# A change to a kernel

A Trainium2 kernel in Tile. Each change is traced through the code before it is run; then its result is given, and at the end why.

## The reference

~~~python
import math
import jax, jax.numpy as jnp
from jax import lax
import numpy as np
D_MODEL = 1024
BATCH = 1
SEQ = 2048
DEPTH = 1
D_MIX = D_MODEL
D_POOL = D_MIX // 2
D_SSM = D_MIX - D_POOL
POOL_WINDOWS = (2, 4, 8, 16)
N_POOL_GROUPS = len(POOL_WINDOWS)
POOL_GROUP = D_POOL // N_POOL_GROUPS
SSM_GROUP = 16
N_SSM_GROUPS = D_SSM // SSM_GROUP
SSM_STATE = 64
D_FF = -(-8 * D_MODEL // (3 * 256)) * 256
RMS_EPS = 1e-6
DT_MIN = 1e-3
DT_MAX = 1e-1
kernel_name = "hybrid_pool_s5_parallel_heads"
def rmsnorm(x, g):
    xf = x.astype(jnp.float32)
    y = xf * lax.rsqrt(jnp.mean(xf * xf, axis=-1, keepdims=True) + RMS_EPS)
    return y.astype(x.dtype) * g
def pool_mixer(u, w_pool, scale):
    b, l, _ = u.shape
    ug = u.astype(jnp.float32).reshape(b, l, N_POOL_GROUPS, POOL_GROUP)
    cs = jnp.cumsum(ug, axis=1)
    n_pos = jnp.arange(1, l + 1, dtype=jnp.float32)
    diffs = []
    for gi, w in enumerate(POOL_WINDOWS):
        c = cs[:, :, gi]
        lagged = jnp.pad(c, ((0, 0), (w, 0), (0, 0)))[:, :l]
        mean = (c - lagged) / jnp.minimum(n_pos, float(w))[None, :, None]
        diffs.append(mean - ug[:, :, gi])
    d = jnp.stack(diffs, axis=2)
    y = jnp.einsum('blgc,gcd->blgd', d, w_pool.astype(jnp.float32)).reshape(b, l, D_POOL)
    return (y * scale.astype(jnp.float32)).astype(u.dtype)
def _complex_affine_combine(e1, e2):
    a1r, a1i, b1r, b1i = e1
    a2r, a2i, b2r, b2i = e2
    ar = a2r * a1r - a2i * a1i
    ai = a2r * a1i + a2i * a1r
    br = a2r * b1r - a2i * b1i + b2r
    bi = a2r * b1i + a2i * b1r + b2i
    return ar, ai, br, bi
def ssm_mixer(u, lam_re, lam_im, log_dt, b_re, b_im, c_re, c_im, d_skip, w_glu, b_glu):
    f32 = jnp.float32
    bsz, l, _ = u.shape
    ug = u.astype(f32).reshape(bsz, l, N_SSM_GROUPS, SSM_GROUP)
    lr, li = lam_re.astype(f32), lam_im.astype(f32)
    dt = jnp.exp(log_dt.astype(f32))[:, None]
    mag = jnp.exp(lr * dt)
    abar_r = mag * jnp.cos(li * dt)
    abar_i = mag * jnp.sin(li * dt)
    den = lr * lr + li * li
    nr, ni = abar_r - 1.0, abar_i
    coef_r = (nr * lr + ni * li) / den
    coef_i = (ni * lr - nr * li) / den
    br, bi = b_re.astype(f32), b_im.astype(f32)
    bbar_r = coef_r[..., None] * br - coef_i[..., None] * bi
    bbar_i = coef_r[..., None] * bi + coef_i[..., None] * br
    bu_r = jnp.einsum('blgh,gph->blgp', ug, bbar_r)
    bu_i = jnp.einsum('blgh,gph->blgp', ug, bbar_i)
    a_r = jnp.broadcast_to(abar_r, (1, l, N_SSM_GROUPS, SSM_STATE))
    a_i = jnp.broadcast_to(abar_i, (1, l, N_SSM_GROUPS, SSM_STATE))
    _, _, s_r, s_i = lax.associative_scan(_complex_affine_combine, (a_r, a_i, bu_r, bu_i), axis=1)
    y = (jnp.einsum('blgp,ghp->blgh', s_r, c_re.astype(f32))
         - jnp.einsum('blgp,ghp->blgh', s_i, c_im.astype(f32))
         + d_skip.astype(f32) * ug).reshape(bsz, l, D_SSM)
    y = jax.nn.gelu(y)
    y = y * jax.nn.sigmoid(y @ w_glu.astype(f32) + b_glu.astype(f32))
    return y.astype(u.dtype)
def swiglu(h, w_gate, w_up, w_down):
    return (jax.nn.silu(h @ w_gate) * (h @ w_up)) @ w_down
def setup_inputs(seed: int = 0) -> dict:
    key = jax.random.key(seed)
    ks = jax.random.split(key, 24)
    f32 = jnp.float32
    nrm = lambda k, s, sc: jax.random.normal(k, s, f32) * sc
    res_scale = (2 * DEPTH) ** -0.5
    n_idx = jnp.arange(SSM_STATE, dtype=f32)
    lam_re = -0.5 + nrm(ks[5], (DEPTH, N_SSM_GROUPS, SSM_STATE), 0.01)
    lam_im = math.pi * n_idx[None, None, :] + nrm(ks[6], (DEPTH, N_SSM_GROUPS, SSM_STATE), 0.01)
    log_dt = jax.random.uniform(ks[7], (DEPTH, N_SSM_GROUPS), f32, math.log(DT_MIN), math.log(DT_MAX))
    return {
        "x": nrm(ks[0], (BATCH, SEQ, D_MODEL), 1.0),
        "norm_mix": 1.0 + nrm(ks[1], (DEPTH, D_MODEL), 0.02),
        "w_in": nrm(ks[2], (DEPTH, D_MODEL, D_MIX), D_MODEL ** -0.5),
        "w_pool": nrm(ks[3], (DEPTH, N_POOL_GROUPS, POOL_GROUP, POOL_GROUP), POOL_GROUP ** -0.5),
        "pool_scale": 1.0 + nrm(ks[4], (DEPTH, D_POOL), 0.02),
        "lam_re": lam_re,
        "lam_im": lam_im,
        "log_dt": log_dt,
        "b_re": nrm(ks[8], (DEPTH, N_SSM_GROUPS, SSM_STATE, SSM_GROUP), (2 * SSM_GROUP) ** -0.5),
        "b_im": nrm(ks[9], (DEPTH, N_SSM_GROUPS, SSM_STATE, SSM_GROUP), (2 * SSM_GROUP) ** -0.5),
        "c_re": nrm(ks[10], (DEPTH, N_SSM_GROUPS, SSM_GROUP, SSM_STATE), (2 * SSM_STATE) ** -0.5),
        "c_im": nrm(ks[11], (DEPTH, N_SSM_GROUPS, SSM_GROUP, SSM_STATE), (2 * SSM_STATE) ** -0.5),
        "d_skip": nrm(ks[12], (DEPTH, N_SSM_GROUPS, SSM_GROUP), 1.0),
        "w_glu": nrm(ks[13], (DEPTH, D_SSM, D_SSM), D_SSM ** -0.5),
        "b_glu": nrm(ks[14], (DEPTH, D_SSM), 0.01),
        "w_out": nrm(ks[15], (DEPTH, D_MIX, D_MODEL), D_MIX ** -0.5 * res_scale),
        "norm_ffn": 1.0 + nrm(ks[16], (DEPTH, D_MODEL), 0.02),
        "w_gate": nrm(ks[17], (DEPTH, D_MODEL, D_FF), D_MODEL ** -0.5),
        "w_up": nrm(ks[18], (DEPTH, D_MODEL, D_FF), D_MODEL ** -0.5),
        "w_down": nrm(ks[19], (DEPTH, D_FF, D_MODEL), D_FF ** -0.5 * res_scale),
        "norm_final": 1.0 + nrm(ks[20], (D_MODEL,), 0.02),
    }
def reference(x, norm_mix, w_in, w_pool, pool_scale, lam_re, lam_im, log_dt, b_re, b_im,
              c_re, c_im, d_skip, w_glu, b_glu, w_out, norm_ffn, w_gate, w_up, w_down,
              norm_final):
    h = x
    for i in range(DEPTH):
        u = rmsnorm(h, norm_mix[i]) @ w_in[i]
        u_pool, u_ssm = u[..., :D_POOL], u[..., D_POOL:]
        y_pool = pool_mixer(u_pool, w_pool[i], pool_scale[i])
        y_ssm = ssm_mixer(u_ssm, lam_re[i], lam_im[i], log_dt[i], b_re[i], b_im[i],
                          c_re[i], c_im[i], d_skip[i], w_glu[i], b_glu[i])
        h = h + jnp.concatenate([y_pool, y_ssm], axis=-1) @ w_out[i]
        h = h + swiglu(rmsnorm(h, norm_ffn[i]), w_gate[i], w_up[i], w_down[i])
    return rmsnorm(h, norm_final)
_drawn_inputs = setup_inputs
def setup_inputs(seed=0):
    import zlib
    import numpy as np
    out = dict(_drawn_inputs(seed))
    spreads = {}
    factors = {'norm_mix': 5.755,
     'pool_scale': 6.846,
     'lam_re': 64.0,
     'lam_im': 43.616,
     'log_dt': 44.56,
     'b_re': 61.28,
     'b_im': 62.256,
     'c_re': 62.248,
     'c_im': 61.488,
     'b_glu': 200.0,
     'norm_ffn': 16.771,
     'norm_final': 25.868}
    for name, (base, spread) in spreads.items():
        noise = np.random.default_rng([zlib.crc32(name.encode()), seed]).standard_normal(out[name].shape)
        drawn = base * np.exp(spread * noise) if base else spread * noise
        out[name] = __import__('jax').numpy.asarray(drawn.astype(out[name].dtype))
    for name, factor in factors.items():
        out[name] = (out[name] * factor).astype(out[name].dtype)
    return out
~~~

## The kernel

This version passes the check below. Parts that the changes do not touch are left out, as marked.

~~~python
import math
from collections import deque
from contextlib import ExitStack
import numpy as np
import concourse.bass as bass
import concourse.tile as tile
from concourse import mybir
from concourse._compat import with_exitstack
from concourse.masks import make_identity
F32 = mybir.dt.float32
F32R = mybir.dt.float32r
I32 = mybir.dt.int32
ALU = mybir.AluOpType
ACTF = mybir.ActivationFunctionType
MUL, ADD, SUB = ALU.mult, ALU.add, ALU.subtract
D = 1024
KD = D // 128
# ... lines 18 to 24 stand in the diff
        self.pool, self.free_ids, self.of = pool, deque(f"{tag}{i}" for i in range(n)), {}
        self.count = 0
    def __call__(self, shape, dt=F32):
# ... lines 28 to 34 left out
    def free(self, *ts):
        for t in ts:
            tag, _ = self.of.pop(id(t))
            self.free_ids.append(tag)
# ... lines 39 to 44 stand in the diff
    def _go(self, e, ap, a, b):
# ... lines 46 to 57 stand in the diff
        self.eng(e).tensor_tensor(out, a, b, op=op)
        self._cost(e, out)
    def ts(self, e, out, a, s0, s1, op0, op1=None):
        if op1 is None:
            self.eng(e).tensor_scalar(out, a, s0, None, op0=op0)
        else:
            self.eng(e).tensor_scalar(out, a, s0, s1, op0=op0, op1=op1)
        self._cost(e, out)
    def stt(self, e, out, a, s, b, op0, op1):
        self.eng(e).scalar_tensor_tensor(out=out, in0=a, scalar=s, in1=b, op0=op0, op1=op1)
        self._cost(e, out)
    def cp(self, e, out, a):
        self.eng(e).tensor_copy(out, a)
        self._cost(e, out)
    def act(self, out, a, func=ACTF.Copy, **kw):
        self.nc.scalar.activation(out=out, in_=a, func=func, **kw)
        self._go("a", out, 0.22, 0.83e-3)
# ... lines 75 to 84 stand in the diff
            s[0] = self.now if r is None else r
        except StopIteration:
            self.sides.remove(s)
    def poll(self):
# ... lines 89 to 94 stand in the diff
        n = 0
        while s in self.sides:
            self.poll()
            self.now += 0.25
            n += 1
            assert n < 4000, "a stream that cannot end"
    def until(self, cond):
        n = 0
        while not cond():
            self.poll()
            self.now += 0.25
            n += 1
            assert n < 4000, "a wait that cannot end"
    def run(self, gen):
# ... lines 109 to 111 left out
def hybrid_kernel(ctx: ExitStack, tc: tile.TileContext, x4, win, wpl, wglu, wout, wg, wu, wd, vecs, pinv,
                  prm, bep, bst, cst, dsk, out4):
    nc = tc.nc
    cpool = ctx.enter_context(tc.tile_pool(name="const", bufs=1))
    spool = ctx.enter_context(tc.tile_pool(name="slots", bufs=1))
    ppool = ctx.enter_context(tc.tile_pool(name="psum", bufs=1, space=bass.MemoryType.PSUM))
    dpool = ctx.enter_context(tc.tile_pool(name="dram", bufs=1, space=bass.MemoryType.DRAM))
    B, S, T = Slots(spool, "b", NB_), Slots(spool, "s", NS_), Slots(spool, "t", NT_)
    PS = Slots(ppool, "p", 8)
    fl = Flow(nc)
    tt, ts, stt, cp, act, mm = fl.tt, fl.ts, fl.stt, fl.cp, fl.act, fl.mm
    def bank():
        return PS([128, 512])
# ... lines 125 to 131 stand in the diff
    nwt = cpool.tile([128, 4, 4], F32, name="nwt")
    sgn = cpool.tile([128, 2], F32, name="sgn")
    psw = cpool.tile([128, 4], F32, name="psw")
    gmix, gffn, gfin = vec[:, 0:8], vec[:, 8:16], vec[:, 16:24]
    pscale, bglu = vec[:, 24:28], vec[:, 28:32]
# ... lines 137 to 140 left out
    def load(dst, src):
        nc.sync.dma_start(dst, src)
    def split(raw, hi, lo, g=None, e="v"):
        if g is None:
            act(hi, raw)
            tt(e, lo, raw, hi.bitcast(F32), SUB)
        else:
            act(hi, raw, scale=g)
            stt(e, lo, raw, g, hi.bitcast(F32), MUL, SUB)
    def sq_add(acc, src, first, e="g"):
        sq = S([128, 2, 512])
        act(sq, src, ACTF.Square)
        if first:
            return sq
        tt(e, acc, acc, sq, ADD)
        S.free(sq)
        return acc
    def rsqrt_cols(acc, idx, e="g"):
        s1 = T([128, 512])
        tt(e, s1, acc[:, 0, :], acc[:, 1, :], ADD)
        S.free(acc)
        yield max(fl.t["a"], fl.t[e]) + 0.5
        ps = bank()
        for j in range(4):
            mm(ps[:, j:j + 1], s1[:, j * 128:(j + 1) * 128], mean, True, True, 0.07)
        T.free(s1)
        a, y, h, hh = (nwt[:, i, :] for i in range(4))
        ts("v", a, ps[:, 0:4], EPS, None, ADD)
        PS.free(ps)
        ts("v", h.bitcast(I32), a.bitcast(I32), 1, None, ALU.logical_shift_right)
        ts("v", y.bitcast(I32), h.bitcast(I32), -1.0, float(0x5F3759DF), MUL, ADD)
        for i in range(3):
            tt("v", h, y, y, MUL)
            tt("v", h, h, a, MUL)
            ts("v", h, h, -0.5, 1.5, MUL, ADD)
            tt("v", rstd[:, idx, :] if i == 2 else y, y, h, MUL)
        yield fl.t["v"] + 1.5
    def rbank(idx):
        diag = T([128, 4, 128])
        for j in range(4):
            ts("v", diag[:, j, :], ident, rstd[:, idx, j:j + 1], None, MUL)
        yield fl.t["v"] + 0.3
        ps = bank()
        for j in range(4):
            mm(ps[:, j * 128:(j + 1) * 128], ones, diag[:, j, :], True, True, 0.22)
# ... lines 186 to 218 stand in the diff
        PS.free(ps)
        Rt[tb] = r
    def a_unit(key, tb, m, ps, last, after_q=None):
        hi, lo = whl[m]
        for q in range(4):
            xh, xl = xhl[key, tb, q]
            for i in range(2):
                k = 2 * q + i
                mm(ps, hi[:, k, :], xh[:, i, :], k == 0, False)
                mm(ps, hi[:, k, :], xl[:, i, :], False, False)
                mm(ps, lo[:, k, :], xh[:, i, :], False, k == 7)
            if last:
                S.free(*xhl.pop((key, tb, q)))
# ... lines 232 to 258 stand in the diff
        cur, prev = u, None
        for l in range(gi + 1):
            s = 1 << l
            yield from room(1, 3)
            nxt = S([128, 8, 128])
            hl = halo[:, gi, l, :]
            if s < 8:
                tt("g", nxt[:, s:8, :], cur[:, s:8, :], cur[:, 0:8 - s, :], ADD)
                tt("g", nxt[:, 0:s, 1:128], cur[:, 0:s, 1:128], cur[:, 8 - s:8, 0:127], ADD)
                tt("g", nxt[:, 0:s, 0], cur[:, 0:s, 0], hl[:, 8 - s:8], ADD)
            else:
                tt("g", nxt[:, :, 1:128], cur[:, :, 1:128], cur[:, :, 0:127], ADD)
                tt("g", nxt[:, :, 0], cur[:, :, 0], hl, ADD)
            if half == 0:
                cp("g", hl, cur[:, :, 127])
            if prev is not None:
                S.free(prev)
            cur = prev = nxt
            yield fl.t["g"] - 2.0
        if half == 0:
            tt("g", cur[:, :, 0:2], cur[:, :, 0:2], pin[:, gi], MUL)
        act(u, u, scale=float(w))
        tt("g", cur, cur, u, SUB)
# ... lines 282 to 306 stand in the diff
    def reduce_angle(a, n1):
        c1 = 6.28125
# ... lines 309 to 336 stand in the diff
        load(W[:, 0:3, :], prm)
        load(raw[:, 0:2], bep)
        bs = S([128, 2, 32, 16])
        load(bs, bst)
        cs_ = S([128, 2, 32, 16])
# ... lines 342 to 412 stand in the diff
        b_r, b_i = raw[:, 0], raw[:, 1]
        tt("g", raw[:, 2], cib, b_i, MUL)
        tt("g", bb[:, 0], crb, b_r, MUL)
        tt("g", bb[:, 0], bb[:, 0], raw[:, 2], SUB)
        tt("g", raw[:, 2], cib, b_r, MUL)
        tt("g", bb[:, 1], crb, b_i, MUL)
        tt("g", bb[:, 1], bb[:, 1], raw[:, 2], ADD)
# ... lines 420 to 435 stand in the diff
    def room(n, keep):
        while S.left() < n + keep:
            yield fl.now + 0.5
    def banks(n):
        while PS.left() < n + 2:
            yield fl.now + 0.5
    mats, tabs, made = {}, {}, set()
    def ssm_table(s, e, keep):
        yield from room(2, keep)
# ... lines 445 to 447 left out
        asn, acs = ss["asn"], ss["acs"]
        fs, fc = wide(asn[:, 0, q, :], 2, sh), wide(acs[:, 0, q, :], 2, sh)
# ... lines 450 to 462 left out
    def ssm_build(b, e, keep):
        yield from room(3, keep)
        pw, bb, bs, cs_ = ss["pw"], ss["bb"], ss["bs"], ss["cs"]
        Q = slice(4 * b, 4 * b + 4)
# ... lines 467 to 471 left out
        br, bi = wide(bb[:, 0, Q, :], 2, sh), wide(bb[:, 1, Q, :], 2, sh)
# ... lines 473 to 507 left out
        for h in range(2):
            ps = bank()
            for i in range(4):
                gg = 8 * b + 4 * h + i
                mm(ps[0:16, i * 128:i * 128 + 16], bs[:, 0, gg, :], cs_[:, 0, gg, :], True, True, 0.07)
                mm(ps[0:16, i * 128 + 16:(i + 1) * 128], bs[:, 0, gg, :],
# ... lines 514 to 516 left out
            tt("v", X[:, 4 * h:4 * h + 4, 0:16], pv[:, :, 0:16], ss["dd"][:, 8 * b + 4 * h:8 * b + 4 * h + 4, :], ADD)
# ... lines 518 to 520 left out
        for j in range(8):
            r = 7 - j
            load(T0[r * 16:(r + 1) * 16, :, 16 * j:128], X[:, :, 0:128 - 16 * j])
        S.free(X)
        mats[b] = (GT, CA, T0)
        yield fl.now + 3
    Ut = {}
    def ssm_load_u(b):
        while B.left() < 1:
            yield fl.now + 1.0
        U = B([128, 8, 256])
        v = us[b].rearrange("(g h) j a c -> j h g (a c)", h=16)
        for j in range(8):
            r = 7 - j
            load(U[r * 16:(r + 1) * 16], v[j])
        Ut[b] = U
        yield fl.now + 5
    def ssm_in(s):
        b, half = divmod(s, 2)
        while b not in mats or b not in Ut:
            yield fl.now + 0.5
        GT, U = mats[b][0], Ut[b]
        yield from banks(2)
        pr, pi = bank(), bank()
        for q in range(2):
            for ri, ps in ((0, pr), (1, pi)):
                for e in range(2):
                    mm(ps[64 * e:64 * e + 64, q * 256:(q + 1) * 256],
                       GT[:, 2 * half + q, ri, 64 * e:64 * e + 64], U[:, 4 * half + 2 * q + e, :], True, True, 0.22)
        vin[s] = (pr, pi)
        if half:
            S.free(GT)
    def ssm_out(s, st):
        b, half = divmod(s, 2)
        CA, T0 = mats[b][1:]
        U = Ut[b]
        for h in range(2):
            yield from banks(1)
            ps = bank()
            for i in range(2):
                g = 2 * h + i
                o = ps[:, i * 256:(i + 1) * 256]
                mm(o, T0[:, 4 * half + g, :], U[:, 4 * half + g, :], True, False, 0.44)
                mm(o, CA[:, 4 * half + g].rearrange("p l h -> p (l h)"), st[:, g, :], False, True, 0.44)
            act(U[:, 4 * half + 2 * h:4 * half + 2 * h + 2, :], ps.rearrange("p (g c) -> p g c", g=2),
                ACTF.Gelu_apprx_tanh)
            PS.free(ps)
            yield
        S.free(st)
        made.add(s)
        if half:
            mats.pop(b)
            S.free(CA, T0)
    vin = {}
    def ssm_lane(keep):
        for s in range(8):
            if s == 0:
                yield from ssm_in(0)
            while s not in tabs or s not in vin:
                yield fl.now + 0.5
            yield from room(3, keep)
            w, tmp, st = S([128, 2, 512]), S([128, 2, 512]), S([128, 4, 256])
            tab, rho = tabs[s], ss["rho"]
            pr, pi = vin.pop(s)
            c, sn = (tab[:, i].rearrange("p q c -> p (q c)") for i in range(2))
            tt("v", w[:, 0], pr, c, MUL)
            tt("v", tmp[:, 0], pi, sn, MUL)
            tt("v", w[:, 1], pi, c, MUL)
            tt("v", tmp[:, 1], pr, sn, MUL)
            PS.free(pr, pi)
            tt("v", w[:, 0], w[:, 0], tmp[:, 0], ADD)
# ... lines 592 to 607 stand in the diff
                tt("v", tmp[:, 1], w[:, 1 - i], sn, MUL)
# ... lines 609 to 617 stand in the diff
        v = ys[b].rearrange("(g h) j a c -> j h g (a c)", h=16)
        for j in range(8):
            load(v[j], U[j * 16:(j + 1) * 16])
        B.free(U)
    def ssm_tables(keep):
        for s in range(8):
            while len(tabs) > 2:
# ... lines 625 to 633 stand in the diff
            yield from ssm_build(b, e, keep)
        T.free(ss["bb"])
        S.free(ss["pw"], ss["bs"], ss["cs"])
    def ssm_io():
        for b in range(4):
            yield from ssm_load_u(b)
            if b:
                while not {2 * b - 2, 2 * b - 1} <= made:
                    yield fl.now + 0.5
                ssm_store(b - 1)
        while not {6, 7} <= made:
            yield fl.now + 0.5
# ... lines 646 to 655 stand in the diff
        while late and (late[0][0] in Rt or len(late) > n):
            tb = late[0][0]
            if tb not in Rt:
                fl.drain(st_side[tb])
            a1_out(*late.popleft())
    def a1_out(tb, mi, ps):
        st = T([128, 512])
        tt("v", st, ps, Rt[tb], MUL)
        PS.free(ps)
        load(us[mi][:, 4 * (tb % 2):4 * (tb % 2) + 4, tb // 2, :], st.rearrange("p (j c) -> p j c", j=4))
# ... lines 666 to 675 stand in the diff
           Rt[tb].rearrange("p (j c) -> p j c", j=4), MUL)
        PS.free(ps)
# ... lines 678 to 684 stand in the diff
            hooks.setdefault((tb, mi), []).append(lambda: f(*a))
# ... lines 686 to 692 stand in the diff
        for gi in range(4):
# ... lines 694 to 732 stand in the diff
        wr = {}
        def wo_load(m):
            wr[m] = S([128, 8, 128])
# ... lines 736 to 742 stand in the diff
                wo[m] = (S([128, 8, 128], F32R), S([128, 8, 128], F32R))
            split(raw, *wo[m][:2])
            S.free(raw)
        def gl_load(i):
            wr["g", i] = S([128, 2, 4, 128])
            for k in range(2):
                load(wr["g", i][:, k], wglu[2 * i + k])
        def gl_split(i):
            raw = wr.pop(("g", i))
            gl[i] = (S([128, 2, 4, 128], F32R), S([128, 2, 4, 128], F32R))
            split(raw, *gl[i])
            S.free(raw)
        yr, yh = {}, {}
        def y_load(tb, i):
            t = yr[tb, i] = S([128, 2, 512])
            for k in range(2):
                kk = 2 * i + k
# ... lines 760 to 773 left out
        def glu(tb):
            zh = {}
            for m in range(4):
                ps = bank()
                wh, wl = gl[m // 2]
# ... lines 779 to 798 left out
        def y_ssm(tb, keep=2):
# ... lines 800 to 808 left out
        def y_pool(tb, keep=2):
# ... lines 810 to 817 left out
        def h_in(tb, keep=2):
# ... lines 819 to 822 left out
        def w_part(tb, m, ks, ps):
            hi, lo = wo[m][:2]
# ... lines 825 to 839 left out
        def h2_make(idx, tb):
            ps = yield from rbank(idx)
            for q in range(4):
                hi, lo = S([128, 2, 512], F32R), S([128, 2, 512], F32R)
# ... lines 844 to 857 left out
        def h_store(tb):
            for q in range(4):
                load(hs[tb][q], ht[tb, q])
                S.free(ht.pop((tb, q)))
        def b_weights():
# ... lines 863 to 865 left out
            for n, t in enumerate(todo + [None]):
                if t is not None:
                    (ld, _), i = pick(t)
                    yield from room(1, 4)
                    ld(i)
# ... lines 871 to 877 stand in the diff
                    sp(i)
        for p in pool_sides[:4]:
            fl.drain(p)
        wprep = fl.side(b_weights())
        yp = fl.side(y_pool(0, 3))
        fl.drain(yp)
        early = []
        for m in range(5):
            fl.until(lambda: m in wo)
            early.append(bank())
            yield from w_part(0, m, range(4), early[m])
        for p in prep + ssm:
# ... lines 890 to 896 stand in the diff
        fl.drain(hin)
        fin = {}
        fr, fw = {}, {}
        def f_load(f, which):
            t = fr[f, which] = S([128, 1024])
            load(t, {"g": wg, "u": wu, "d": wd}[which][f])
        def f_split(f, which):
            raw = fr.pop((f, which))
            if which == "d":
                t = B([128, 2, 8, 128], F32R)
# ... lines 907 to 909 left out
            split(raw.rearrange("p (k c) -> p k c", k=8), *fw[f, which][:2])
# ... lines 911 to 917 left out
        for tb in range(4):
            nxt = []
            for m in range(8):
                if tb < 3:
# ... lines 922 to 925 left out
                    elif m == 5:
                        nxt.append(fl.side(h_in(tb + 1)))
# ... lines 928 to 933 left out
                fl.until(lambda: m in wo)
# ... lines 935 to 937 left out
                    ps, ks = bank(), range(8)
                yield from w_part(tb, m, ks, ps)
# ... lines 940 to 946 stand in the diff
            for n in nxt:
                fl.drain(n)
# ... lines 949 to 953 left out
        def gu_unit(f, tb, last):
            pg, pu = bank(), bank()
            for ps, which in ((pg, "g"), (pu, "u")):
                hi, lo = fw[f, which]
# ... lines 958 to 976 left out
        def down(g, tbs):
            for tb in tbs:
                for m in range(8):
                    ps = bank()
                    for i in range(2):
                        f = 2 * g + i
                        dh, dl = fw[f, "d"][:2]
# ... lines 984 to 1012 left out
        def ffn(hh, tbs, nxt):
# ... lines 1014 to 1066 left out
            if nxt:
                fl.drain(fin["h2", nxt[0]])
# ... lines 1069 to 1076 left out
        for s in list(fl.sides):
            fl.drain(s)
    with tc.manual_schedule():
# ... lines 1080 to 1083 left out
        nc.vector.memset(sgn[0:64, 0:1], 1.0)
        nc.vector.memset(sgn[64:128, 0:1], -1.0)
        nc.vector.memset(sgn[0:64, 1:2], -1.0)
        nc.vector.memset(sgn[64:128, 1:2], 1.0)
        fl.run(main())
def _layout(i):
    c = np.ascontiguousarray
# ... lines 1091 to 1098 stand in the diff
    def par(a):
        ep = a.reshape(16, 2, 64).transpose(1, 2, 0).reshape(128, 16)
        return np.concatenate([ep, np.concatenate([a.T, a.T], 0)], 1)
    ldt = np.broadcast_to(i["log_dt"][0][:, None], (32, 64))
    prm = np.stack([par(i["lam_re"][0]), par(i["lam_im"][0]), par(ldt)], 1)
    br, bi, cr, ci = i["b_re"][0], i["b_im"][0], i["c_re"][0], i["c_im"][0]
    ep = lambda a: a.reshape(16, 2, 64, 16).transpose(1, 2, 0, 3).reshape(128, 16, 16)
    bep = np.stack([ep(br), ep(bi)], 1)
    pb = lambda a: a.transpose(1, 0, 2)
    pc = lambda a: a.transpose(2, 0, 1)
    cat = np.concatenate
    bst = np.stack([cat([pb(br), pb(bi)], 0), cat([pb(bi), pb(br)], 0)], 1)
    cst = np.stack([cat([pc(cr), pc(ci)], 0), cat([pc(ci), pc(cr)], 0)], 1)
# ... lines 1112 to 1121 left out
def kernel(**inputs):
# ... lines 1123 to 1126 left out
    for name, a in _layout({n: np.asarray(a) for n, a in inputs.items()}).items():
        arrays[f"in_{name}_dram"] = a
        args.append(nc.dram_tensor(f"in_{name}_dram", a.shape, mybir.dt.from_np(a.dtype), kind="ExternalInput").ap())
# ... lines 1130 to 1134 left out
~~~

## The check

Each version is built for the chip and then run in the instruction-level simulator with its race detector on. The run must end, and the outputs must be finite and agree with the reference within bounds. A version can fail by a data race, a semaphore race, a deadlock, NaN or inf, wrong values, a read of memory that it has not written, or a refusal by the build. The simulator fills memory that was never written with NaN and refuses most reads of bytes that still belong to an earlier tile. Tile gives a tile its slot at its first write; tiles of one tag take their slots in the order in which the code first writes them, while other ready work may be reordered; a deadlock over slots is found when the kernel is built.

## Change 1, to the kernel above

~~~diff
--- before.py
+++ after.py
@@ -18,7 +18,7 @@
 FF = 2816
 NF = FF // 128
 EPS = 1e-6
-NB_, NS_, NT_ = 3, 44, 8
+NB_, NS_, NT_ = 2, 46, 8
 MAGIC = 12582912.0
 class Slots:
     def __init__(self, pool, tag, n):
@@ -39,6 +39,7 @@
     def left(self):
         return len(self.free_ids)
 class Flow:
+    BACK = 4.0
     def __init__(self, nc):
         self.nc, self.now, self.sides = nc, 0.0, []
         self.t = {"v": 0.0, "a": 0.0, "g": 0.0}
@@ -46,12 +47,12 @@
         n = 1
         for s in ap.shape[1:]:
             n *= s
-        self.t[e] = max(self.t[e], self.now) + a + b * n
+        self.t[e] = max(self.t[e], self.now) + max(a + b * n, 0.2)
     def eng(self, e):
         return {"v": self.nc.vector, "g": self.nc.gpsimd}[e]
     def _cost(self, e, out):
         if e == "v":
-            self._go("v", out, 0.08, 1.04e-3)
+            self._go("v", out, 0.11, 1.04e-3)
         else:
             self._go("g", out, 0.1, 2.17e-3)
     def tt(self, e, out, a, b, op):
@@ -75,10 +76,14 @@
     def mm(self, out, l, r, start, stop, us=0.217):
         self.nc.tensor.matmul(out, l, r, start=start, stop=stop)
         self.now += us
-    def side(self, gen):
-        s = [self.now, gen]
-        self.sides.append(s)
+    def side(self, gen, kind="v"):
+        s = [self.now, gen, kind]
+        self.sides.insert(0 if kind is None else len(self.sides), s)
         return s
+    def late(self, kind):
+        if kind == "v":
+            return max(self.t["v"], self.t["a"]) > self.now + self.BACK
+        return kind == "g" and self.t["g"] > self.now + 6.0
     def _step(self, s):
         try:
             r = next(s[1])
@@ -89,6 +94,8 @@
         for s in list(self.sides):
             n = 0
             while s in self.sides and s[0] <= self.now and n < 4:
+                if self.late(s[2]):
+                    break
                 self._step(s)
                 n += 1
     def drain(self, s):
@@ -125,7 +132,7 @@
     ident = cpool.tile([128, 128], F32, name="ident")
     ones = cpool.tile([128, 128], F32, name="ones")
     mean = cpool.tile([128, 1], F32, name="mean")
-    vec = cpool.tile([128, 32], F32, name="vec")
+    vec = cpool.tile([128, 64], F32, name="vec")
     pin = cpool.tile([128, 4, 8, 2], F32, name="pin")
     halo = cpool.tile([128, 4, 4, 8], F32, name="halo")
     rstd = cpool.tile([128, 12, 4], F32, name="rstd")
@@ -186,33 +193,39 @@
         T.free(diag)
         return ps
     xraw, xhl, whl = {}, {}, {}
+    def need(n):
+        fl.until(lambda: S.left() >= n)
     def x_load(key, tb, q):
+        need(1)
         xraw[key, tb, q] = S([128, 2, 512])
         load(xraw[key, tb, q], x4[tb][:, 2 * q:2 * q + 2, :])
     xacc = {}
     def x_split(key, tb, q):
         raw = xraw.pop((key, tb, q))
+        need(3)
         hi, lo = S([128, 2, 512], F32R), S([128, 2, 512], F32R)
         for i in range(2):
             g = gmix[:, 2 * q + i:2 * q + i + 1]
             split(raw[:, i, :], hi[:, i, :], lo[:, i, :], g)
         if key == 1:
-            xacc[tb] = sq_add(xacc.get(tb), raw, q == 0)
+            xacc[tb] = sq_add(xacc.get(tb), raw, q == 0, "v" if tb in (3, 0) else "g")
         S.free(raw)
         xhl[key, tb, q] = (hi, lo)
     wraw = {}
     def w_load(m):
+        need(1)
         wraw[m] = S([128, 8, 128])
         load(wraw[m], win[m])
     def w_split(m):
         raw = wraw.pop(m)
+        need(2)
         hi, lo = S([128, 8, 128], F32R), S([128, 8, 128], F32R)
         split(raw, hi, lo)
         S.free(raw)
         whl[m] = (hi, lo)
     Rt = {}
     def stats_x(tb):
-        yield from rsqrt_cols(xacc.pop(tb), tb)
+        yield from rsqrt_cols(xacc.pop(tb), tb, "v" if tb in (3, 0) else "g")
         ps = yield from rbank(tb)
         r = T([128, 512])
         act(r, ps)
@@ -232,27 +245,26 @@
                 if after_q:
                     after_q(q)
             yield
-    def phase_a(key, ms, nxt, unit_done, hooks):
-        for tb in range(4):
+    ORD = {1: (1, 2, 3, 0), 2: (0, 1, 2, 3)}
+    def phase_a(key, ms, unit_done, hooks):
+        for n in range(4):
+            tb = ORD[key][n]
             for mi, m in enumerate(ms):
                 last = mi == 3
-                if mi == 0 and key == 1 and tb == 0:
-                    st = None
-                for h in hooks.get((tb, mi), []):
+                for h in hooks.get((n, mi), []):
                     h()
-                if last and (tb < 3 or nxt is not None):
-                    kk, tn = (key, tb + 1) if tb < 3 else (nxt, 0)
-                    x_split(kk, tn, 0)
-                    def after(q, kk=kk, tn=tn):
+                after = None
+                if last and n < 3:
+                    tn = ORD[key][n + 1]
+                    x_split(key, tn, 0)
+                    def after(q, tn=tn):
                         if q < 3:
-                            x_split(kk, tn, q + 1)
-                else:
-                    after = None
+                            x_split(key, tn, q + 1)
                 ps = bank()
-                yield from a_unit(key, tb, m, ps, last, after)
-                unit_done(tb, mi, ps)
+                yield from a_unit(key, tb, m, ps, last and not (key == 1 and n == 3), after)
+                unit_done(n, tb, mi, ps)
     ut = {}
-    wplhl = {}
+    wplt = {}
     def pool_unit(gi, half):
         u = ut.pop((gi, half))
         w = 2 << gi
@@ -282,25 +294,18 @@
         S.free(u)
         d = cur
         yield fl.t["g"] + 0.3
-        yield from room(2, 3)
-        dh, dl = S([128, 8, 128], F32R), S([128, 8, 128], F32R)
-        split(d, dh, dl)
-        S.free(d)
-        yield max(fl.t["v"], fl.t["a"]) + 0.3
-        wh, wl = wplhl["h"], wplhl["l"]
         for jb in range(2):
             tb = 2 * half + jb
+            yield from banks(1)
             ps = bank()
-            a, b = dh[:, 4 * jb:4 * jb + 4, :], dl[:, 4 * jb:4 * jb + 4, :]
-            mm(ps, wh[:, gi, :], a, True, False)
-            mm(ps, wh[:, gi, :], b, False, False)
-            mm(ps, wl[:, gi, :], a, False, True)
+            mm(ps, wplt["w"][:, gi, :], d[:, 4 * jb:4 * jb + 4, :], True, True, 0.86)
             y = T([128, 512])
             act(y, ps, scale=psw[:, gi:gi + 1])
             PS.free(ps)
             load(yps[gi][tb], y)
             T.free(y)
-        S.free(dh, dl)
+            yield
+        S.free(d)
     ss = {}
     def wide(ap, axis, shape):
         return ap.unsqueeze(axis).to_broadcast(shape)
@@ -309,28 +314,36 @@
         r = 2 * math.pi - c1
         c2 = float(np.float32(round(r * 2 ** 20) / 2 ** 20))
         c3 = r - c2
-        ts("v", n1, a, 1.0 / (2 * math.pi), MAGIC, MUL, ADD)
-        ts("v", n1, n1, -MAGIC, None, ADD)
+        k = n1[1]
+        n1 = n1[0]
+        ts("g", n1, a, 1.0 / (2 * math.pi), MAGIC, MUL, ADD)
+        ts("g", n1, n1, -MAGIC, None, ADD)
         for c in (c1, c2, c3):
-            stt("v", a, n1, -c, a, MUL, ADD)
-        ts("v", a, a, 3.1415925, -3.1415925, ALU.min, ALU.max)
+            ts("g", k, n1, c, None, MUL)
+            tt("g", a, a, k, SUB)
+            yield
+        ts("g", a, a, 3.1415925, -3.1415925, ALU.min, ALU.max)
     def exp_poly(dst, src, n1, r, p):
-        ts("v", r, src, -87.0, 88.0, ALU.max, ALU.min)
-        ts("v", n1, r, 1.0 / math.log(2.0), MAGIC, MUL, ADD)
-        ts("v", n1, n1, -MAGIC, None, ADD)
+        ts("g", r, src, -87.0, 88.0, ALU.max, ALU.min)
+        ts("g", n1, r, 1.0 / math.log(2.0), MAGIC, MUL, ADD)
+        ts("g", n1, n1, -MAGIC, None, ADD)
         hi = 0.693359375
-        stt("v", r, n1, -hi, r, MUL, ADD)
-        stt("v", r, n1, -(math.log(2.0) - hi), r, MUL, ADD)
-        ts("v", dst.bitcast(I32), n1, 127.0, 8388608.0, ADD, MUL)
-        ts("v", p, r, 1.0 / 5040, None, MUL)
-        for k in range(6, 0, -1):
-            stt("v", p, p, 1.0 / math.factorial(k), r, ADD, MUL)
-        stt("v", dst, p, 1.0, dst, ADD, MUL)
+        for c in (hi, math.log(2.0) - hi):
+            ts("g", p, n1, c, None, MUL)
+            tt("g", r, r, p, SUB)
+        yield
+        ts("g", dst.bitcast(I32), n1, 127.0, 8388608.0, ADD, MUL)
+        ts("g", p, r, 1.0 / 5040, 1.0 / 720, MUL, ADD)
+        for k in range(5, -1, -1):
+            tt("g", p, p, r, MUL)
+            ts("g", p, p, 1.0 / math.factorial(k), None, ADD)
+            yield
+        tt("g", dst, p, dst, MUL)
     def sincos(a, sn, cs):
         act(sn, a, ACTF.Sin)
         act(cs, a, ACTF.Sin, scale=0.5)
-        tt("v", cs, cs, cs, MUL)
-        ts("v", cs, cs, -2.0, 1.0, MUL, ADD)
+        tt("g", cs, cs, cs, MUL)
+        ts("g", cs, cs, -2.0, 1.0, MUL, ADD)
     def ssm_params():
         W = S([128, 20, 48])
         raw = S([128, 4, 16, 16])
@@ -342,71 +355,71 @@
         load(cs_, cst)
         ds = cpool.tile([16, 32], F32, name="ds")
         load(ds, dsk)
-        yield fl.now + 8
+        yield fl.now + 5
         lr, li, ld = W[:, 0], W[:, 1], W[:, 2]
         dt, ex, n1, r, p = W[:, 3], W[:, 4:6], W[:, 6:8], W[:, 8:10], W[:, 10:12]
         f = lambda t: t.rearrange("p a b -> p (a b)")[:, 0:64]
-        exp_poly(dt, ld, n1[:, 0], r[:, 0], p[:, 0])
-        yield fl.t["v"] - 4
+        yield from exp_poly(dt, ld, n1[:, 0], r[:, 0], p[:, 0])
         a = f(ex)
         th = W[:, 12]
-        tt("v", a[:, 0:48], lr, dt, MUL)
-        ts("v", a[:, 48:64], a[:, 0:16], 8.0, None, MUL)
-        tt("v", th, li, dt, MUL)
+        tt("g", a[:, 0:48], lr, dt, MUL)
+        ts("g", a[:, 48:64], a[:, 0:16], 8.0, None, MUL)
+        tt("g", th, li, dt, MUL)
+        yield from reduce_angle(th, (n1[:, 0], n1[:, 1]))
+        ang_, asc = S([128, 2, 512]), S([128, 2, 2, 16, 16])
+        ang, an1 = ang_[:, 0], ang_[:, 1]
+        asn, acs = asc[:, 0], asc[:, 1]
+        fa = lambda t: t.rearrange("p a b c -> p (a b c)")
+        tt("g", ang.rearrange("p (a q i) -> p a q i", a=2, i=16),
+           th[:, 0:16].unsqueeze(1).unsqueeze(3).to_broadcast([128, 2, 16, 16]),
+           vec[:, 32:64].rearrange("p (a i) -> p a i", a=2).unsqueeze(2).to_broadcast([128, 2, 16, 16]), MUL)
+        an2 = S([128, 512])
+        yield from reduce_angle(ang, (an1, an2))
+        S.free(an2)
         e = f(W[:, 13:15])
-        exp_poly(e, a, f(n1), f(r), f(p))
-        reduce_angle(th, n1[:, 0])
-        yield fl.t["v"] - 4
-        ang_, asc = S([128, 2, 2, 16, 16]), S([128, 2, 2, 16, 16])
-        ang, an1, asn, acs = ang_[:, 0], ang_[:, 1], asc[:, 0], asc[:, 1]
-        for i in range(16):
-            ts("v", ang[:, 0, :, i], th[:, 0:16], 8.0 * i, None, MUL)
-            ts("v", ang[:, 1, :, i], th[:, 0:16], 128.0 * i, None, MUL)
-        yield fl.t["v"] - 4
-        fa = lambda t: t.rearrange("p a b c -> p (a b c)")
-        reduce_angle(fa(ang), fa(an1))
-        yield fl.t["v"] - 4
+        yield from exp_poly(e, a, f(n1), f(r), f(p))
         sn, cs = W[:, 15], W[:, 16]
         sincos(th, sn, cs)
-        sincos(fa(ang), fa(asn), fa(acs))
+        sincos(ang, fa(asn), fa(acs))
         S.free(ang_)
         pw = S([128, 2, 48, 9])
         pr, pi = pw[:, 0], pw[:, 1]
         nc.vector.memset(pr[:, :, 0], 1.0)
         nc.vector.memset(pi[:, :, 0], 0.0)
-        tt("v", pr[:, :, 1], e[:, 0:48], cs, MUL)
-        tt("v", pi[:, :, 1], e[:, 0:48], sn, MUL)
-        yield fl.t["v"] - 4
+        tt("g", pr[:, :, 1], e[:, 0:48], cs, MUL)
+        tt("g", pi[:, :, 1], e[:, 0:48], sn, MUL)
+        yield
         nr, den, t1, cr, ci = W[:, 3], W[:, 4], W[:, 5], W[:, 6], W[:, 7]
         ni = pi[:, :, 1]
-        ts("v", nr, pr[:, :, 1], -1.0, None, ADD)
-        tt("v", den, lr, lr, MUL)
-        tt("v", t1, li, li, MUL)
-        tt("v", den, den, t1, ADD)
+        ts("g", nr, pr[:, :, 1], -1.0, None, ADD)
+        tt("g", den, lr, lr, MUL)
+        tt("g", t1, li, li, MUL)
+        tt("g", den, den, t1, ADD)
         nc.vector.reciprocal(den, den)
-        tt("v", cr, nr, lr, MUL)
-        tt("v", t1, ni, li, MUL)
-        tt("v", cr, cr, t1, ADD)
-        tt("v", cr, cr, den, MUL)
-        tt("v", ci, ni, lr, MUL)
-        tt("v", t1, nr, li, MUL)
-        tt("v", ci, ci, t1, SUB)
-        tt("v", ci, ci, den, MUL)
-        yield fl.t["v"] - 4
+        tt("g", cr, nr, lr, MUL)
+        tt("g", t1, ni, li, MUL)
+        tt("g", cr, cr, t1, ADD)
+        tt("g", cr, cr, den, MUL)
+        yield
+        tt("g", ci, ni, lr, MUL)
+        tt("g", t1, nr, li, MUL)
+        tt("g", ci, ci, t1, SUB)
+        tt("g", ci, ci, den, MUL)
         tmp = S([128, 2, 48, 4])
         for n in (1, 2, 4):
             o, i_ = slice(n + 1, 2 * n + 1), slice(1, n + 1)
             sh = [128, 48, n]
             br, bi = wide(pr[:, :, n], 2, sh), wide(pi[:, :, n], 2, sh)
             t0, t1_ = tmp[:, 0, :, 0:n], tmp[:, 1, :, 0:n]
-            tt("v", t0, pr[:, :, i_], br, MUL)
-            tt("v", t1_, pi[:, :, i_], bi, MUL)
-            tt("v", pr[:, :, o], t0, t1_, SUB)
-            tt("v", t0, pr[:, :, i_], bi, MUL)
-            tt("v", t1_, pi[:, :, i_], br, MUL)
-            tt("v", pi[:, :, o], t0, t1_, ADD)
+            tt("g", t0, pr[:, :, i_], br, MUL)
+            tt("g", t1_, pi[:, :, i_], bi, MUL)
+            tt("g", pr[:, :, o], t0, t1_, SUB)
+            yield
+            tt("g", t0, pr[:, :, i_], bi, MUL)
+            tt("g", t1_, pi[:, :, i_], br, MUL)
+            tt("g", pi[:, :, o], t0, t1_, ADD)
+            yield
         S.free(tmp)
-        yield fl.t["v"] - 4
         sh = [128, 16, 16]
         crb, cib = wide(cr[:, 0:16], 2, sh), wide(ci[:, 0:16], 2, sh)
         bb = T([128, 2, 16, 16])
@@ -420,16 +433,16 @@
         S.free(raw)
         yield fl.t["g"] - 2
         sh = [128, 32, 16]
-        ts("v", ci[:, 16:48], ci[:, 16:48], sgn[:, 1:2], None, MUL)
+        ts("g", ci[:, 16:48], ci[:, 16:48], sgn[:, 1:2], None, MUL)
         tt("g", bs[:, 1], bs[:, 1], wide(ci[:, 16:48], 2, sh), MUL)
         tt("g", bs[:, 0], bs[:, 0], wide(cr[:, 16:48], 2, sh), MUL)
         tt("g", bs[:, 0], bs[:, 0], bs[:, 1], ADD)
-        ts("v", cs_[:, 0], cs_[:, 0], sgn[:, 0:1], None, MUL)
+        ts("g", cs_[:, 0], cs_[:, 0], sgn[:, 0:1], None, MUL)
         dd = bs[0:16, 1]
         cp("g", dd, wide(ds, 2, [16, 32, 16]))
         tt("g", dd, dd, ident[0:16, 0:16].unsqueeze(1).to_broadcast([16, 32, 16]), MUL)
         rho = cpool.tile([128, 16], F32, name="rho")
-        cp("v", rho, e[:, 48:64])
+        cp("g", rho, e[:, 48:64])
         S.free(W)
         ss.update(pw=pw, bb=bb, bs=bs, cs=cs_, dd=dd, rho=rho, asn=asn, acs=acs, asc=asc)
         yield max(fl.t["g"], fl.t["v"])
@@ -592,16 +605,16 @@
             tt("v", w[:, 1], w[:, 1], tmp[:, 1], SUB)
             nc.gpsimd.memset(st[:, :, 0], 0.0)
             if s < 7:
-                fl.side(ssm_in(s + 1))
-            yield fl.t["v"] - 2
+                fl.side(ssm_in(s + 1), None)
+            yield
             for i in range(2):
                 for q in range(2):
                     z = w[:, i, q * 256:(q + 1) * 256]
                     nc.vector.tensor_tensor_scan(
                         out=z, data0=rho[:, 2 * s + q:2 * s + q + 1].to_broadcast([128, 256]), data1=z,
                         initial=0.0, op0=MUL, op1=ADD)
-                    fl.t["v"] += 0.6
-            yield fl.t["v"] - 2
+                    fl.t["v"] += 0.66
+            yield
             f = lambda t, e: t[64 * e:64 * e + 64].rearrange("p (q c) -> p q c", q=2)[:, :, 0:255]
             for i in range(2):
                 tt("v", tmp[:, 0], w[:, i], c, MUL)
@@ -609,9 +622,9 @@
                 for e in range(2):
                     tt("v", st[64 * i:64 * i + 64, e::2, 1:256], f(tmp[:, 0], e), f(tmp[:, 1], e),
                        ADD if i else SUB)
-                yield fl.t["v"] - 2
+                yield
             S.free(w, tmp, tabs.pop(s))
-            o = fl.side(ssm_out(s, st))
+            o = fl.side(ssm_out(s, st), None)
             o[0] = fl.t["v"] + 0.5
     def ssm_store(b):
         U = Ut.pop(b)
@@ -625,9 +638,10 @@
                 yield fl.now + 0.5
             yield from ssm_table(s, "g", keep)
         S.free(ss["asc"])
-    def ssm_prep(e, keep, streams):
+    def ssm_prep(e, keep, prep):
         yield from ssm_params()
-        streams.append(fl.side(ssm_tables(keep)))
+        prep[0][2] = "v"
+        prep.append(fl.side(ssm_tables(keep), "g"))
         for b in range(4):
             while len(mats) > 1:
                 yield fl.now + 0.5
@@ -646,10 +660,10 @@
         yield fl.t["a"] + 0.3
         ssm_store(3)
     late = deque()
-    def a1_done(tb, mi, ps):
+    def a1_done(n, tb, mi, ps):
         late.append((tb, mi, ps))
         a1_flush(4)
-        if tb == 3:
+        if n == 3:
             S.free(*whl.pop(4 + mi))
             w_split(3 - mi)
     def a1_flush(n):
@@ -666,10 +680,11 @@
         T.free(st)
     st_side = {}
     pool_sides = []
-    def a2_done(tb, mi, ps):
+    def a2_done(n, tb, mi, ps):
         half, jb = divmod(tb, 2)
         gi = 3 - mi
         if jb == 0:
+            need(1)
             ut[gi, half] = S([128, 8, 128])
         u = ut[gi, half]
         tt("v", u[:, 4 * jb:4 * jb + 4, :], ps.rearrange("p (j c) -> p j c", j=4),
@@ -678,7 +693,7 @@
         if mi == 3:
             T.free(Rt.pop(tb))
         if jb == 1:
-            pool_sides.append(fl.side(pool_unit(gi, half)))
+            pool_sides.append(fl.side(pool_unit(gi, half), "g"))
     def main():
         hooks = {}
         def at(tb, mi, f, *a):
@@ -686,7 +701,7 @@
         w_load(4)
         load(vec, vecs)
         for q in range(4):
-            x_load(1, 0, q)
+            x_load(1, 1, q)
         for m in (5, 6, 7):
             w_load(m)
         load(pin, pinv)
@@ -694,39 +709,37 @@
             nc.gpsimd.tensor_scalar(psw[:, gi:gi + 1], pscale[:, gi:gi + 1], 0.5 / (1 << gi), None, op0=MUL)
         w_split(4)
         for q in range(4):
-            x_split(1, 0, q)
-        st_side[0] = fl.side(stats_x(0))
+            x_split(1, 1, q)
+        st_side[1] = fl.side(stats_x(1), None)
+        fl.now += 7.0
         w_split(5)
         at(0, 1, w_split, 6)
         at(0, 2, w_split, 7)
-        for tb in range(4):
-            kk, tn = (1, tb + 1) if tb < 3 else (2, 0)
-            for q in range(4):
-                at(tb, 1 if q < 2 else 2, x_load, kk, tn, q)
-            if tb:
-                hooks.setdefault((tb, 0), []).insert(0, lambda tb=tb: st_side.__setitem__(tb, fl.side(stats_x(tb))))
-        prep = []
-        at(0, 1, lambda: prep.append(fl.side(ssm_prep("v", 5, prep))))
+        for n in range(4):
+            if n < 3:
+                for q in range(4):
+                    at(n, 2 if q < 2 else 3, x_load, 1, ORD[1][n + 1], q)
+            if n:
+                tb = ORD[1][n]
+                hooks.setdefault((n, 0), []).insert(0, lambda tb=tb: st_side.__setitem__(tb, fl.side(stats_x(tb), None)))
+        prep, ssm = [], []
+        at(0, 1, lambda: prep.append(fl.side(ssm_prep("v", 5, prep), "g")))
         for i in range(4):
             at(3, i, w_load, 3 - i)
         def wpl_load():
-            wplhl["raw"] = S([128, 4, 128])
-            load(wplhl["raw"], wpl)
-        def wpl_split():
-            t = S([128, 2, 4, 128], F32R)
-            wplhl.update(h=t[:, 0], l=t[:, 1], t=t)
-            split(wplhl["raw"], t[:, 0], t[:, 1])
-            S.free(wplhl.pop("raw"))
+            wplt["w"] = T([128, 4, 128])
+            load(wplt["w"], wpl)
         at(3, 2, wpl_load)
-        at(3, 3, wpl_split)
-        yield from phase_a(1, (4, 5, 6, 7), 2, a1_done, hooks)
+        at(3, 3, lambda: ssm.extend([fl.side(ssm_io(), None), fl.side(ssm_lane(2))]))
+        yield from phase_a(1, (4, 5, 6, 7), a1_done, hooks)
         a1_flush(0)
-        ssm = [fl.side(ssm_io()), fl.side(ssm_lane(2))]
         hooks.clear()
+        for q in range(4):
+            xhl[2, 0, q] = xhl.pop((1, 0, q))
         for tb in range(3):
             for q in range(4):
-                at(tb, 1 if q < 2 else 2, x_load, 2, tb + 1, q)
-        yield from phase_a(2, (3, 2, 1, 0), None, a2_done, hooks)
+                at(tb, 2 if q < 2 else 3, x_load, 2, tb + 1, q)
+        yield from phase_a(2, (3, 2, 1, 0), a2_done, hooks)
         for m in range(4):
             S.free(*whl.pop(m))
         wo, gl = {}, {}
@@ -736,7 +749,7 @@
             load(wr[m], wout[m])
         def wo_split(m):
             raw = wr.pop(m)
-            if m > 4:
+            if m > 5:
                 t = B([128, 2, 8, 128], F32R)
                 wo[m] = (t[:, 0], t[:, 1], t)
             else:
@@ -871,7 +884,7 @@
                 if n:
                     (_, sp), i = pick(todo[n - 1])
                     yield fl.now + 1.5
-                    if i > 4:
+                    if i > 5:
                         while B.left() < 1:
                             yield fl.now + 0.5
                     yield from room(2, 3)
@@ -890,7 +903,7 @@
             fl.drain(p)
         for p in pool_sides:
             fl.drain(p)
-        S.free(wplhl.pop("t"))
+        T.free(wplt.pop("w"))
         ysm = fl.side(y_ssm(0))
         hin = fl.side(h_in(0))
         fl.drain(ysm)
@@ -940,7 +953,7 @@
                 w_done(tb, m, ps)
                 if tb == 3:
                     ws_ = wo.pop(m)
-                    S.free(*ws_) if m <= 4 else B.free(ws_[2])
+                    S.free(*ws_) if m <= 5 else B.free(ws_[2])
             for i in range(4):
                 S.free(*yh.pop((tb, i)))
             fin[tb] = fl.side(h_finish(tb))
@@ -1091,8 +1104,10 @@
     x = i["x"].reshape(2, 128, 2, 4, 8, 128).transpose(0, 2, 5, 4, 3, 1).reshape(4, 128, 8, 512)
     cols = lambda w, k: w.reshape(k, 128, -1, 128).transpose(2, 1, 0, 3)
     vec = lambda v: v.reshape(-1, 128).T
+    steps = np.arange(16, dtype=np.float32)
     vecs = np.concatenate([vec(i["norm_mix"][0]), vec(i["norm_ffn"][0]), vec(i["norm_final"]),
-                           vec(i["pool_scale"][0]), vec(i["b_glu"][0])], 1)
+                           vec(i["pool_scale"][0]), vec(i["b_glu"][0]),
+                           np.broadcast_to(np.concatenate([8.0 * steps, 128.0 * steps]), (128, 32))], 1)
     pos = (np.arange(8)[:, None] + 8 * np.arange(2)[None, :] + 1).astype(np.float32)
     pinv = np.stack([np.float32(2 << g) / np.minimum(pos, np.float32(2 << g)) for g in range(4)]).astype(np.float32)
     pinv = np.broadcast_to(pinv, (128, 4, 8, 2))
~~~

### Trace

**Step 1, the hunks in order.**
- `NB_, NS_` go from 3, 44 to 2, 46. `BACK`, the 0.2 floor in `_go`, the `kind` of a side and `late` alter the trace-time model.
- `vec` widens to 64 columns. `need` is added in `x_load`, `x_split`, `w_load`, `w_split`.
- `sq_add` and `stats_x` use "v" for tb 3 and 0. `phase_a` walks `ORD`, and the last x tiles of phase 1 are kept for phase 2.
- `pool_unit` uses one fp32 matmul from `wplt["w"]`, a T tile.
- `reduce_angle`, `exp_poly`, `sincos` and `ssm_params` move to Pool. The angle tables come from `vec[:, 32:64]`.
- The lane yields plainly, and `ssm_in` and `ssm_out` become kind None. `ssm_io` and `ssm_lane` start at hook (3, 3).
- `wo` moves to B for m > 5 only. `_layout` appends the steps.

**Step 2, space.** A b slot is 8·256·4 = 8192 bytes, an s slot 4096, a t slot 2048. Before: 24576 + 180224 + 16384 = 221184. After: 16384 + 188416 + 16384 = 221184. The printed constants are ident 512, ones 512, mean 4, vec 256, pin 256, halo 512, rstd 192, nwt 64, sgn 8, psw 16, ds 128, rho 64, which is 2524 bytes. The sum is 223708 against 229376 active bytes. The passing code already stood above the 208 KiB that the Trainium skill (SBUF) calls usable, so its builder did not reserve the full 16 KiB scratch; the growth is 128 bytes in `vec`. The sum leaves 5668 of the active bytes, less whatever scratch is reserved, and the lines left out are unchanged.

**Step 3, the new vec columns.** 8+8+8+4+4 = 32, then `8.0 * steps` and `128.0 * steps` give columns 32 to 63. `th[:, 0:16].unsqueeze(1).unsqueeze(3)` is [128,1,16,1]. The vec view is [128,2,16], then [128,2,1,16]. Both broadcast to [128,2,16,16], and for a = 1, q = 3, i = 5 the product is th[3]·640, as the removed loop gave. `load(vec, vecs)` is issued in `main` before `ssm_prep` starts, so the bytes are written first.

**Step 4, is `exp_poly` still the same polynomial?** p = r/5040 + 1/720. The loop k = 5..0 multiplies by r and adds 1/120, 1/24, 1/6, 1/2, 1, 1. Then `dst = p * dst`. The old form applied `(p + c) * r` and a final `(p + 1.0) * dst`; these are equal. The scratch rows n1, r, p (W 6 to 11) are clear of `a` (4, 5), `th` (12) and `e` (13, 14). With log_dt scaled to about -308..-102 the clamp at -87 yields a tiny dt, so Pool rounding has no weight here.

**Step 5, `reduce_angle`.** `n1` is a pair. For th it is W[:, 6] and W[:, 7], dead after the first `exp_poly`. For ang it is `an1 = ang_[:, 1]` and `an2`, freed only after `yield from` returns. `k = n1*c`, then `a - k`, equals the old fused term. All operands are in SBUF, so Pool can reach them. Pool-to-Pool reads stay in their own partitions here, and Tile places the semaphores.

**Step 6, the order of x.** n = 0: tb 1, loaded and split by the preamble, statistics in `st_side[1]`. Hooks (0,2) and (0,3) load tb 2 q 0,1 and q 2,3. Hooks run before `x_split(key, tn, 0)` at mi = 3, so the raw tiles exist. n = 1 leads to tb 3, n = 2 to tb 0. At n = 3 `last and not (...)` keeps `xhl[1, 0, q]`, and `main` renames it to `[2, 0, q]`. The scale `gmix` is the same for both keys, so the values match. Phase 2 then loads tb 1, 2, 3. `S.free(*whl.pop(4 + mi))` precedes `w_split(3 - mi)`, as before.

**Step 7, does `ssm_io` read `us[0]` before tb 0 is written there?** It now starts at hook (3,3), before `a1_flush(0)`. `ssm_load_u(0)` reads all of `us[0]`, including what `a1_out(0, 0, ps)` stores. That store is emitted only if `Rt[0]` exists when `a1_done` runs for mi = 2, because three or four waiting units do not force the drain. Let t0 be the start of (3,0). One unit is 24·0.217 = 5.2. The last x splits leave ScalarE at about t0+4.2 and VectorE near t0+4. `stats_x(0)` adds s1 and resumes near t0+5.2. The fifteen small operations at 0.2, with `w_split(3)` at 1.17, reach about t0+9, plus 1.5 is t0+10.4. The four diag operations and 0.3 give t0+12 to t0+13, and `Rt[0]` is set. The mi = 2 `a1_done` falls at about t0+16.8, counting the side's matmuls.

**Step 8, correction on that margin.** Kind "v" sides (builds) may add up to about 4 of VectorE backlog, which would use most of the margin. By n = 3, more than 60 later, `while len(mats) > 1` has probably stopped the builds at two. The order therefore holds by a few microseconds of model time, not by a guard. `us[1]` follows 5 later, under the same flush.

**Step 9, B with two slots.** U0 and U1 fill both. `ssm_store(0)` frees one and `ssm_load_u(2)` takes it without a yield; the same happens for 3. wo 6 and 7 wait on `B.left() < 1`. The early units use only wo 0..4, so no circle closes. The "d" weights' feeding lines in `ffn` are left out; nothing printed shows a third slot being needed.

**Step 10, T slots and PSUM.** At the peak: four Rt, bb, wpl, plus one or two short-lived tiles, so at most 8. `pool_unit` waits for `PS.left() >= 3`; five early banks leave exactly 3. `ssm_in` needs 4 free, so it must have run before the fifth early bank. The lane starts earlier than before and VectorE lost the pool splits, so this eases.

**Step 11, the pool matmul.** Stationary `wplt["w"][:, gi, :]` [128,128] and moving [128,4,128] are both fp32 with 512 columns, one bank, start and stop true. The weight is loaded at (3,2), before the first unit, and freed after every pool side drains. `prep[0]` exists when `ssm_params` ends.

**Step 12, weighing.** No certain fault was found. The riskiest new access is the read of `us[0]` at hook (3,3), closed only by `a1_flush(4)` finding tb 0 in `Rt`; a miss would read unwritten DRAM. The next risks are slot exhaustion in left-out `ffn` lines and the `ssm_in` bank wait. The forecast is a pass.

Verdict before the run: it passes the check (chance of passing: 66 in 100).

### Result

The version produced NaN or inf.

~~~text
NonfiniteError: us0_76 has 16384 nan elements, 50%
~~~

## Trying a fix

The message names `us0_76`: half of a read, 16384 elements, is NaN. One load of `ssm_load_u(0)` takes `v[j]`, 16·8·256 = 32768 elements, so half is one value of a. At j = 0 the a = 0 half comes from tb 0, the last block in `ORD[1]`. Its store stands in `a1_out(0, 0, ps)`, which waits in `late` while `Rt[0]` is missing and at most four units are queued. The `a1_flush(4)` after mi = 2 passed it by, against the estimate of step 7. The hook `at(3, 3, ...)` set this off by starting `ssm_io` before `a1_flush(0)`, so the read was written ahead of the store. A repair must tie each load to its four stores. A guard in `ssm_load_u` does so for every b and keeps the early start.

~~~diff
--- before.py
+++ after.py
@@ -538,7 +538,7 @@
         mats[b] = (GT, CA, T0)
         yield fl.now + 3
-    Ut = {}
+    Ut, u_sent = {}, set()
     def ssm_load_u(b):
-        while B.left() < 1:
+        while B.left() < 1 or not {(tb, b) for tb in range(4)} <= u_sent:
             yield fl.now + 1.0
         U = B([128, 8, 256])
@@ -678,4 +678,5 @@
         PS.free(ps)
         load(us[mi][:, 4 * (tb % 2):4 * (tb % 2) + 4, tb // 2, :], st.rearrange("p (j c) -> p j c", j=4))
+        u_sent.add((tb, mi))
         T.free(st)
     st_side = {}
~~~

Each U load is now emitted after all four stores into its `us[b]`, so every element it reads has a writer. The wait cannot last: `a1_flush(0)` drains `st_side[0]` and emits the rest without needing `ssm_io`. No slot or byte is added. The new risk is a shifted lane that meets the `ssm_in` bank wait or a tight s count; the shift is about one unit. A fault hidden behind the NaN remains possible. Chance of passing: 83 in 100.

The patched version passed the check.

The run confirms that issuing all four stores into `us[b]` before the U load removes the NaN; the patched version was not run on a chip. The patch cures the fault, and its two edits were tested together. It orders slightly more than needed: a `v[j]` with j from 4 to 7 takes only tb 1 and tb 3, yet waits for tb 0 as well. The try's "must" is too strict: creating `ssm_io` after `a1_flush(0)`, as before the change, also gives the order. Its "keeps the early start" holds for the side only. `ssm_io` is still created at hook (3, 3), but the missing store of tb 0 can be emitted only from the `a1_done` of mi = 3 or from `a1_flush(0)`, so the first U load falls about where it stood before the change.

## Why change 1 failed

The rule comes from the check: the simulator fills memory that was never written with NaN, and here the load of `us[0]` met that fill. A load has a store to depend on only if that store was issued before it in the code, and a store issued later cannot supply the load. Before the change, creating `ssm_io` after `a1_flush(0)` gave that order.

A chip would be harmed too (not run): the code itself reads DRAM before the kernel writes it, so the load returns whatever was there.

The trace in hindsight. Step 7 found the right read and the right missing guard. It then closed the question with a time estimate, `Rt[0]` at t0+12 to 13 against a flush near t0+16.8. The run refutes that estimate: the store was not issued ahead of the load, so `Rt[0]` was still missing at that flush. Step 8 admitted that only model time held the order, but its conclusion that the order holds by a few microseconds is false, and so is the pass that step 12 forecast.

Step 8 also assumed a bound that the code does not give: "Kind "v" sides (builds) may add up to about 4". `poll` tests `late` before `_step`; one step may then issue everything up to the generator's next yield, so the backlog can end well above `BACK`. It also took it as probable that the builds had stopped by n = 3: `while len(mats) > 1` caps them at two, but no line shows that the cap had been reached by then.

What the printed code did show is that `ssm_load_u` waits only for `B.left() < 1` to end, and that neither `Rt` nor `late` is consulted before the loads. Which work delayed the stats side, no output tells. Step 8's remark that `us[1]` follows 5 later also rested on model time, with no guard in the code; `u_sent` in the patched version covers each `us[b]`.

To carry over. When a change starts a consumer of a buffer before the flush that emitted its stores, look for a condition, or an order fixed by the code itself, that puts every store the load reads ahead of it. A margin in the kernel's own trace-time model is no guard, especially where a backlog limit is tested only before a step.
